# A change to a kernel

A Trainium2 kernel in Tile. Each change is traced through the code before it is run; then its result is given, and at the end why.

## The inputs

From the reference program:

~~~python
D_MODEL = 1024
BATCH = 1
SEQ = 1024
DEPTH = 2
N_MIXERS = 2
RMS_EPS = 1e-6
ROPE_THETA = 10000.0
Q_BLOCK = 128
MAX_POS_OFFSET = 4096
DA_HEADS = 8
DA_QK_DIM = 64
DA_V_DIM = 2 * DA_QK_DIM
DA_WIDTH = DA_HEADS * DA_V_DIM
MLA_HEADS = 8
MLA_Q_LORA = 384
MLA_KV_LORA = 256
MLA_NOPE = 128
MLA_ROPE = 64
MLA_V = 128
MLA_WIDTH = MLA_HEADS * MLA_V
MLA_IN = MLA_Q_LORA + MLA_KV_LORA + MLA_ROPE + MLA_WIDTH
kernel_name = "hybrid_diffattn_mla_adaln_encoder"
_drawn_inputs = setup_inputs
def setup_inputs(seed: int = 0) -> dict:
    key = jax.random.key(seed)
    ks = jax.random.split(key, 24)
    f32 = jnp.float32
    nrm = lambda k, shape, fan_in: jax.random.normal(k, shape, f32) * (fan_in ** -0.5)
    gain = lambda k, n: 1.0 + 0.02 * jax.random.normal(k, (n,), f32)
    D = D_MODEL
    x = jax.random.normal(ks[0], (BATCH, SEQ, D), f32)
    c = jax.random.normal(ks[1], (BATCH, D), f32)
    offs = jax.random.randint(ks[2], (BATCH, 1), 0, MAX_POS_OFFSET, dtype=jnp.int32)
    positions = offs + jnp.arange(SEQ, dtype=jnp.int32)[None, :]
    return {
        "x": x,
        "c": c,
        "positions": positions,
        "ada_w0": nrm(ks[3], (D, 3 * D), D),
        "ada_b0": 0.02 * jax.random.normal(ks[4], (3 * D,), f32),
        "norm_g0": gain(ks[5], D),
        "w_in0": nrm(ks[6], (D, 4 * DA_WIDTH), D),
        "lam_q1": 0.1 * jax.random.normal(ks[7], (DA_QK_DIM,), f32),
        "lam_k1": 0.1 * jax.random.normal(ks[8], (DA_QK_DIM,), f32),
        "lam_q2": 0.1 * jax.random.normal(ks[9], (DA_QK_DIM,), f32),
        "lam_k2": 0.1 * jax.random.normal(ks[10], (DA_QK_DIM,), f32),
        "subln_g": gain(ks[11], DA_V_DIM),
        "w_out0": nrm(ks[12], (DA_WIDTH, D), DA_WIDTH),
        "ada_w1": nrm(ks[13], (D, 3 * D), D),
        "ada_b1": 0.02 * jax.random.normal(ks[14], (3 * D,), f32),
        "norm_g1": gain(ks[15], D),
        "w_in1": nrm(ks[16], (D, MLA_IN), D),
        "q_a_norm_g": gain(ks[17], MLA_Q_LORA),
        "w_q_b": nrm(ks[18], (MLA_Q_LORA, MLA_HEADS * (MLA_NOPE + MLA_ROPE)), MLA_Q_LORA),
        "kv_a_norm_g": gain(ks[19], MLA_KV_LORA),
        "w_kv_b": nrm(ks[20], (MLA_KV_LORA, MLA_HEADS * (MLA_NOPE + MLA_V)), MLA_KV_LORA),
        "w_out1": nrm(ks[21], (MLA_WIDTH, D), MLA_WIDTH),
        "final_norm_g": gain(ks[22], D),
    }
def setup_inputs(seed=0):
    import zlib
    import numpy as np
    out = dict(_drawn_inputs(seed))
    spreads = {}
    factors = {'ada_b0': 2.765,
     'norm_g0': 6.017,
     'lam_q1': 200.0,
     'lam_k1': 64.0,
     'lam_q2': 8.0,
     'lam_k2': 8.0,
     'subln_g': 6.983,
     'ada_b1': 4.924,
     'norm_g1': 8.0,
     'q_a_norm_g': 8.0,
     'kv_a_norm_g': 8.0,
     'final_norm_g': 19.962}
    for name, (base, spread) in spreads.items():
        noise = np.random.default_rng([zlib.crc32(name.encode()), seed]).standard_normal(out[name].shape)
        drawn = base * np.exp(spread * noise) if base else spread * noise
        out[name] = __import__('jax').numpy.asarray(drawn.astype(out[name].dtype))
    for name, factor in factors.items():
        out[name] = (out[name] * factor).astype(out[name].dtype)
    return out
~~~

## The kernel

This version passes the check below. Parts that the changes do not touch are left out, as marked.

~~~python
import math
from contextlib import ExitStack
import numpy as np
import concourse.bass as bass
import concourse.tile as tile
from concourse import mybir
from concourse._compat import with_exitstack
from concourse.masks import make_identity
F32 = mybir.dt.float32
F32R = mybir.dt.float32r
I32 = mybir.dt.int32
BF16 = mybir.dt.bfloat16
AF = mybir.ActivationFunctionType
ALU = mybir.AluOpType
AX = mybir.AxisListType
PSUM = bass.MemoryType.PSUM
DRAM = bass.MemoryType.DRAM
P = 128
D = 1024
T = 1024
NT = T // P
KT = D // P
HF = 512
NH = 8
QL = 384
KVL = 256
EPS = 1e-6
_W = [("c", KT), ("norm_g0", KT), ("ada_bsh0", KT), ("ada_bsc0", KT), ("norm_g1", KT), ("ada_bsh1", KT),
      ("ada_bsc1", KT), ("subln_g", 1), ("q_a_norm_g", 3), ("kv_a_norm_g", 2), ("inv", 1)]
VEC, NVEC = {}, 0
# ... lines 31 to 33 left out
DEF = 7
DEF1 = 0
FILL0 = ((1, 1, 1, 1, 1, 1), (1, 1, 1, 1, 1, 1))
PIN0 = ""
PIN7 = 1
FILL1 = ((1, 0, 1, 0), (0, 1, 0, 0)) * 4
PIN1 = ""
SPL1 = 2
Z_PRE = 8
PRE0 = (0,0,0,0,0,1,2,3)
PRE1 = (0, 0, 0, 0, 0, 1, 2, 2)
OW0 = (3, 3)
OP0 = (6, 4)
OW1 = (2, 4)
OP1 = (12, 4)
LAST = [((0, 1, 2, 3),), ((0, 1), (2,), (3,))]
Z_LAST = 2
G_WAIT = 4
ADA_B = 5
X1_AT = 6
WQ_AT = 6
TAB_AT = 8
H_ACT = ()
SQ = 0
HL_V = (0,)
SKEW1 = 3
X_ACT0 = (0, 2)
X_ACT1 = ()
ADA_FIRST = True
FIN_LAG = 1
SKEW = 2
# ... lines 65 to 67 left out
def f32v(ap):
    return ap.bitcast(F32)
@with_exitstack
def trunk(ctx: ExitStack, tc: tile.TileContext, A, out):
# ... lines 72 to 74 left out
        def __init__(self, eng, letter):
            self.eng, self.letter = eng, letter
        def __getattr__(self, name):
            op = getattr(self.eng, name)
            def call(*args, **kw):
                ins = op(*args, **kw)
                if self.letter in pinned:
                    tc.keep_in_program_order(ins)
                return ins
            return call
    SP = nc.sync
    PE, V, S, G = Eng(nc.tensor, "p"), Eng(nc.vector, "v"), Eng(nc.scalar, "s"), Eng(nc.gpsimd, "g")
    def pool(stack, name, bufs=1, side="left", space=None):
        kw = dict(name=name, bufs=bufs, reuse_waits="tile")
        if space is not None:
            kw["space"] = space
            if space == DRAM:
                kw.pop("reuse_waits")
        else:
            kw["side"] = side
        return stack.enter_context(tc.tile_pool(**kw))
    const = pool(ctx, "const")
    sm = pool(ctx, "sm", bufs=4)
    pst = ExitStack()
    ps = None
    NB = {}
    psa = pool(ctx, "psacc", bufs=1, space=PSUM)
    turn = 0
    def psum(name, **tags):
        nonlocal ps, turn
        pst.close()
        NB.clear()
        NB.update(tags)
        turn = 0
        ps = pool(pst, name, bufs=1, space=PSUM)
    def bank(tag, name, shape=None):
        nonlocal turn
        if tag == "acc":
            turn += 1
            if (turn - 1) % (2 + NB.get("accx", 0)) < 2:
                return psa.tile([P, HF], F32, name=name, tag="acc", bufs=2)
            tag = "accx"
        return ps.tile(shape or [P, HF], F32, name=name, tag=tag, bufs=NB[tag])
    dr = pool(ctx, "dr", bufs=1, space=DRAM)
    wst = pool(ctx, "wst", side="right")
    vS = [[dr.tile([4, 2, P, 2, 4, P], F32, name=f"vS{l}_{f}") for f in range(2)] for l in range(2)]
    oS = [dr.tile([NH, 2, P, HF], F32, name=f"oS{l}") for l in range(2)]
    x1S = dr.tile([NT, P, D], F32, name="x1S")
    zS = dr.tile([NH, 2, P, HF], F32, name="zS")
    gateS = [dr.tile([1, D], F32, name=f"gateS{l}") for l in range(2)]
    ident = const.tile([P, P], F32, name="ident")
    make_identity(nc, ident)
    ones = const.tile([P, P], F32, name="ones")
    V.memset(ones, 1.0)
    onesr = const.tile([P, 2], F32R, name="onesr")
    V.tensor_copy(onesr, ones[:, 0:2])
    cosT = const.tile([P, T], F32, name="cosT")
    sinT = const.tile([P, T], F32, name="sinT")
    vec = const.tile([P, NVEC], F32, name="vec")
    SP.dma_start(vec, A["vec"])
    def part(name):
        lo, n = VEC[name]
        return vec[:, lo : lo + n]
    csb = part("c")
    sc = const.tile([P, KT], F32, name="sc")
    et = sm.tile([P, KT], F32, name="et")
    S.activation(et, csb, AF.Exp, scale=-1.0)
    V.tensor_scalar(et, et, 1.0, None, op0=ALU.add)
    V.reciprocal(et, et)
    V.tensor_mul(sc, csb, et)
    mods = []
    for l in range(2):
        a_ = const.tile([P, KT], F32, name=f"moda{l}")
        b_ = const.tile([P, KT], F32, name=f"modb{l}")
        mods.append((part(f"norm_g{l}"), part(f"ada_bsh{l}"), part(f"ada_bsc{l}"), a_, b_))
    g8 = const.tile([P, 1], F32, name="g8")
    V.tensor_scalar(g8, part("subln_g"), 0.5 * (1.0 - LAM0), None, op0=ALU.mult)
    qag, kvg, inv = part("q_a_norm_g"), part("kv_a_norm_g"), part("inv")
    neglam = const.tile([P, 1], F32, name="neglam")
    def rsqrt(w, n, y=None):
        if y is None:
            y = sm.tile([P, n], F32, name="rq_y")
        t = sm.tile([P, n], F32, name="rq_t")
        V.tensor_scalar(y.bitcast(I32), w.bitcast(I32), -0.5, float(0x5F3759DF), op0=ALU.mult, op1=ALU.add)
        for _ in range(3):
            V.tensor_mul(t, w, y)
            V.scalar_tensor_tensor(out=t, in0=t, scalar=-0.5, in1=y, op0=ALU.mult, op1=ALU.mult)
            V.scalar_tensor_tensor(out=y, in0=t, scalar=1.5, in1=y, op0=ALU.add, op1=ALU.mult)
        return y
    def mm3(psum, ah, al, bh, bl, first, last):
        PE.matmul(psum, ah, bh, start=first, stop=False)
        PE.matmul(psum, ah, bl, start=False, stop=False)
        PE.matmul(psum, al, bh, start=False, stop=last)
    def load_strip(srcs, nks, wp=None, pair_of=None):
        hi, lo = [], []
        for src, nk in zip(srcs, nks):
            raw = wst.tile([P, HF], F32, name="wraw", tag="wraw", bufs=2)
            SP.dma_start(raw[:, : nk * P], src)
            n = nk * P
            if pair_of:
                h_, l_ = pair_of()
            else:
                h_ = (wp or wst).tile([P, HF], F32R, name="wh", tag="whl", bufs=4 if wp else 6)
                l_ = (wp or wst).tile([P, HF], F32R, name="wl", tag="whl", bufs=4 if wp else 6)
# ... lines 179 to 185 left out
    def strip_half(w, rhs, half):
        hi, lo = w
        acc = bank("acc", "acc")
        n = len(hi)
        for k in range(n):
            rh, rl = rhs[k][half]
            mm3(acc, hi[k], lo[k], rh, rl, k == 0, k == n - 1)
        return acc
    def gen_half(w, rhs, half, consume):
        hi, lo = w
        n = len(hi)
        for k in range(n):
            if k == 0:
                acc = bank("acc", "acc")
            rh, rl = rhs[k][half]
            mm3(acc, hi[k], lo[k], rh, rl, k == 0, k == n - 1)
            if k == n - 1:
                consume(acc)
            yield
    def gen_strips(items, w=None):
        w = w or items[0][0]()
        for i, (_, rhs, consume) in enumerate(items):
            nxt = None
            for half in range(2):
                if half == 1 and i + 1 < len(items):
                    nxt = items[i + 1][0]()
                yield from gen_half(w, rhs, half, lambda acc, half=half, consume=consume: consume(acc, half))
            w = nxt
    class Side:
        def __init__(self):
            self.q = []
        def add(self, *entries):
            self.q += entries
        def tick(self):
            if self.q:
                t = self.q.pop(0)
                if t:
                    t()
        def flush(self):
            while self.q:
                self.tick()
    side, side_n = Side(), Side()
    class Stream:
        def __init__(self, gen):
            self.gen = gen
            self.count = 0
        def step(self, n):
            for _ in range(n):
                if next(self.gen, self) is self:
                    return
                self.count += 1
                side.tick()
                side_n.tick()
    def rope(rp, acc, half, scale):
        cs = slice(half * HF, half * HF + HF)
        raw = rp.tile([P, HF], F32, name="rp_raw", tag="rp", bufs=6)
        sw = rp.tile([P, HF], F32, name="rp_sw", tag="rp", bufs=6)
        r = rp.tile([P, HF], F32, name="rp_r", tag="rp", bufs=6)
        if scale == 1.0:
            S.copy(raw, acc)
        else:
            S.mul(raw, acc, scale)
        for q in range(4):
            SP.dma_start(sw[q * 32 : q * 32 + 32], raw[(q ^ 1) * 32 : (q ^ 1) * 32 + 32])
        G.tensor_mul(r, raw, cosT[:, cs])
        G.tensor_mul(sw, sw, sinT[:, cs])
        def fin():
            V.tensor_add(r, r, sw)
            return r
        return fin
    def stack_k(t, r):
        V.tensor_copy(t[0:64, 0, :], r[0:64])
        V.tensor_copy(t[64:128, 1, :], r[64:128])
        G.tensor_sub(t[64:128, 0, :], r[0:64], f32v(t[0:64, 0, :]))
        G.tensor_sub(t[0:64, 1, :], r[64:128], f32v(t[64:128, 1, :]))
    def stack_q(qa, qb, r):
        V.tensor_copy(qa[0:64, 0, :], r[0:64])
        V.tensor_copy(qa[64:128, 1, :], r[64:128])
        G.tensor_sub(qb[0:64, 0, :], r[0:64], f32v(qa[0:64, 0, :]))
        G.tensor_sub(qb[64:128, 1, :], r[64:128], f32v(qa[64:128, 1, :]))
        for t in (qa, qb):
            SP.dma_start(f32v(t[64:128, 0, :]), f32v(t[0:64, 0, :]))
            SP.dma_start(f32v(t[0:64, 1, :]), f32v(t[64:128, 1, :]))
    def store_v(l, sp, acc, tt, fh):
        hi = sp.tile([P, HF], F32R, name="v_h", tag="vst", bufs=4)
        lo = sp.tile([P, HF], F32R, name="v_l", tag="vst", bufs=4)
        S.copy(hi, acc)
        V.tensor_sub(lo, acc, f32v(hi))
        th, tl = tt // 4, tt % 4
        for hl, t in ((0, hi), (1, lo)):
            SP.dma_start(
                vS[l][fh][:, th, :, hl, tl, :].rearrange("h p d -> p h d"),
                f32v(t).rearrange("p (h d) -> p h d", h=4),
            )
    def load_v(vp, l, h):
        vt = []
        for th in range(2):
            t = vp.tile([P, 2, 4, P], F32R, name="vt", tag="vt", bufs=3)
            SP.dma_start(f32v(t), vS[l][h // 4][h % 4, th])
            vt.append(t)
        return vt
    def transpose_p(p, pth, ptl, t, kh):
        tr = bank("tr", "tr", [P, 4, P])
        for j in range(4):
            kt = kh * 4 + j
            PE.transpose(tr[:, j, :], p[:, kt * P : (kt + 1) * P], ident)
        dst = slice(t * P, (t + 1) * P)
        S.copy(pth[kh][:, :, dst], tr)
        V.tensor_sub(ptl[kh][:, :, dst], tr, f32v(pth[kh][:, :, dst]))
    def pv(o_, vt, pth, ptl, kh):
        for j in range(4):
            mm3(o_, vt[kh][:, 0, j, :], vt[kh][:, 1, j, :], pth[kh][:, j, :], ptl[kh][:, j, :], kh + j == 0, kh * 4 + j == NT - 1)
    def alloc_pt(ap_):
        pth = [ap_.tile([P, 4, 2 * P], F32R, name="pth", tag="pt", bufs=6) for _ in range(2)]
        ptl = [ap_.tile([P, 4, 2 * P], F32R, name="ptl", tag="pt", bufs=6) for _ in range(2)]
        return pth, ptl
    def softmax_part(ap_, s_ps, zs):
        nm = sm.tile([P, 1], F32, name="nm")
        V.reduce_max(nm, s_ps, axis=AX.X, negate=True)
        e = ap_.tile([P, T], F32, name="e", tag="e", bufs=3)
        S.activation(e, s_ps, AF.Exp, bias=nm, scale=1.0, accum_out=zs)
        return e
    def bcast_rows(sp, y, tag, bufs):
        d_ = dr.tile([HF], F32, name="bc_d", tag="bcd", bufs=4)
        SP.dma_start(d_.rearrange("(p t) -> p t", p=P), y)
        b = sp.tile([P, HF], F32, name="bc_s", tag=tag, bufs=bufs)
        SP.dma_start(b, d_[None, :].to_broadcast([P, HF]))
        return b.rearrange("p (q t) -> p t q", t=4)
    def t3(ap_):
        return ap_.rearrange("p (t q) -> p t q", t=4)
    def mod_load(j, mp):
        wh = []
        for f in range(2):
            w_ = mp.tile([P, 4, 2 * P], F32, name="ada", tag="ada", bufs=ADA_B)
            SP.dma_start(w_, A["ada_ss0"][j, :, 4 * f : 4 * f + 4, :])
            wh.append(w_)
        return wh
    def mod_sum(wh, mp):
        acc = mp.tile([P, 2 * P], F32, name="adacc", tag="adacc", bufs=3)
        for k in range(KT):
            w_ = wh[k // 4][:, k % 4, :]
            if k == 0:
                i = V.tensor_scalar(acc, w_, sc[:, k : k + 1], None, op0=ALU.mult)
            else:
                i = V.scalar_tensor_tensor(out=acc, in0=w_, scalar=sc[:, k : k + 1], in1=acc, op0=ALU.mult, op1=ALU.add)
        return acc, i.ins
    def mod_fin(j, acc):
        g, bsh, bsc, a_, b_ = mods[0]
        pt = bank("m", "mps")
        for s in range(2):
            PE.matmul(pt[:, s : s + 1], acc[:, s * P : (s + 1) * P], ones[:, 0:1], start=True, stop=True)
        V.tensor_add(b_[:, j : j + 1], pt[:, 0:1], bsh[:, j : j + 1])
        V.tensor_scalar(a_[:, j : j + 1], pt[:, 1:2], bsc[:, j : j + 1], 1.0, op0=ALU.add, op1=ALU.add)
        V.tensor_mul(a_[:, j : j + 1], a_[:, j : j + 1], g[:, j : j + 1])
    def mod_acc(src, mp, nb=3):
        acc = mp.tile([P, D], F32, name="gacc", tag="gacc", bufs=1)
        for k in range(KT):
            w = mp.tile([P, D], F32, name="gw", tag="mw", bufs=nb)
            SP.dma_start(w, src[k])
            if k == 0:
                V.tensor_scalar(acc, w, sc[:, 0:1], None, op0=ALU.mult)
            else:
                V.scalar_tensor_tensor(out=acc, in0=w, scalar=sc[:, k : k + 1], in1=acc, op0=ALU.mult, op1=ALU.add)
        return acc
    def gen_mods(mp):
        g, bsh, bsc, a_, b_ = mods[1]
        for src, s in ((A["ada_g0"], 2), (A["ada_ss1"][0], 0), (A["ada_ss1"][1], 1)):
            for f in range(2):
                fs = slice(f * HF, (f + 1) * HF)
                acc = mp.tile([P, HF], F32, name="macc", tag="macc", bufs=1)
                for k in range(KT):
                    w = mp.tile([P, HF], F32, name="mw", tag="mw", bufs=2)
                    SP.dma_start(w, src[k][:, fs])
                    if k == 0:
                        V.tensor_scalar(acc, w, sc[:, 0:1], None, op0=ALU.mult)
                    else:
                        V.scalar_tensor_tensor(out=acc, in0=w, scalar=sc[:, k : k + 1], in1=acc, op0=ALU.mult, op1=ALU.add)
                    yield
                pt = bank("acc", "mps1")
                if s == 2:
                    row = mp.tile([1, HF], F32, name="grow", tag="mw", bufs=2)
                    SP.dma_start(row, A["ada_bg0"][:, fs])
                    PE.matmul(pt[0:1, :], ones[:, 0:1], acc, start=True, stop=True)
                    V.tensor_add(row, pt[0:1, :], row)
                    SP.dma_start(gateS[0][:, fs], row)
                else:
                    js = slice(f * 4, f * 4 + 4)
                    for j in range(4):
                        PE.matmul(pt[:, j : j + 1], acc[:, j * P : (j + 1) * P], ones[:, 0:1], start=True, stop=True)
                    if s == 0:
                        V.tensor_add(b_[:, js], pt[:, 0:4], bsh[:, js])
                    else:
                        V.tensor_add(a_[:, js], pt[:, 0:4], bsc[:, js])
                        V.scalar_tensor_tensor(out=a_[:, js], in0=a_[:, js], scalar=1.0, in1=g[:, js], op0=ALU.add, op1=ALU.mult)
                yield
    def mod_gate(l, mp, nb=3):
        acc = mod_acc(A[f"ada_g{l}"], mp, nb)
        row = mp.tile([1, D], F32, name="grow", tag="grow", bufs=1)
        SP.dma_start(row, A[f"ada_bg{l}"])
        for f in range(2):
            pt = bank("m", "gps")
            PE.matmul(pt[0:1, :], ones[:, 0:1], acc[:, f * HF : (f + 1) * HF], start=True, stop=True)
            V.tensor_add(row[:, f * HF : (f + 1) * HF], pt[0:1, :], row[:, f * HF : (f + 1) * HF])
        SP.dma_start(gateS[l], row)
    def norm_x(ss, xs, on_act=()):
        V.tensor_scalar(ss, ss, 1.0 / D, EPS, op0=ALU.mult, op1=ALU.add)
        y = rsqrt(ss, len(xs))
        for j, x_ in enumerate(xs):
            for piece in x_:
                if j in on_act:
                    S.mul(piece, piece, y[:, j : j + 1])
                else:
                    V.tensor_scalar(piece, piece, y[:, j : j + 1], None, op0=ALU.mult)
    def h_chunk(l, xn4, k, dst, hp, on_act=False, sub=G):
# ... lines 400 to 407 left out
        tmp = hp.tile([P, n, P], F32, name="h32", tag="h32", bufs=2)
# ... lines 409 to 416 left out
    h0 = [[(Hp.tile([P, HF], F32R, name=f"h0h{k}_{f}"), Hp.tile([P, HF], F32R, name=f"h0l{k}_{f}")) for f in range(2)] for k in range(KT)]
# ... lines 418 to 423 left out
    def load_x(half):
        xs = []
        for j in range(4):
            if half == 1 and j > 1:
                xs.append([wp.tile([P, HF], F32, name="xth", tag="rp", bufs=6) for _ in range(2)])
            else:
                xs.append([p1.tile([P, D], F32, name="xt", tag="xt", bufs=6)])
            for i, x_ in enumerate(xs[j]):
                n = D // len(xs[j])
                SP.dma_start(x_, A["x"][half * 4 + j, :, i * n : i * n + n])
        return xs
    def rms_x(xs, on_act):
        ss = sm.tile([P, 4], F32, name="xss")
        for j, x_ in enumerate(xs):
            for i, piece in enumerate(x_):
                junk = p1.tile([P, D], BF16, name="junk", tag="junk", bufs=1)
                dst = ss[:, j : j + 1] if i == 0 else sm.tile([P, 1], F32, name="xs2")
                S.activation(junk[:, : piece.shape[1]], piece, AF.Square, accum_out=dst)
                if i:
                    V.tensor_add(ss[:, j : j + 1], ss[:, j : j + 1], dst)
        norm_x(ss, xs, on_act)
    def load_wv(l, k, fh, src, eng=G):
        raw = p1b.tile([P, HF], F32, name="wvr", tag="wvr", bufs=2)
        SP.dma_start(raw, src)
        h_ = p1b.tile([P, HF], F32R, name="wvh", tag="wv", bufs=16)
        l_ = p1b.tile([P, HF], F32R, name="wvl", tag="wv", bufs=16)
        S.copy(h_, raw)
        eng.tensor_sub(l_, raw, f32v(h_))
        return h_, l_
    psum("ps1", accx=3, tr=2, m=1)
    posi = p1.tile([P, 256], I32, name="posi", tag="adacc", bufs=3)
# ... lines 455 to 457 left out
    ang = p1.tile([P, 256], F32, name="ang", tag="adacc", bufs=3)
    kk = p1.tile([P, 256], F32, name="kk", tag="adacc", bufs=3)
    V.tensor_copy(ang, posi)
    V.tensor_scalar(ang, ang, inv[:, 0:1], None, op0=ALU.mult)
    MAGIC = float(1.5 * 2 ** 23)
# ... lines 463 to 465 left out
    PI = float(np.float32(3.1415925))
# ... lines 467 to 469 left out
        V.scalar_tensor_tensor(out=ang, in0=kk, scalar=-C, in1=ang, op0=ALU.mult, op1=ALU.add)
    V.tensor_scalar(ang, ang, PI, -PI, op0=ALU.min, op1=ALU.max)
    nsin = p1.tile([P, 256], F32, name="nsin", tag="h32", bufs=2)
    S.activation(kk, ang, AF.Sin, scale=0.5)
    S.activation(nsin, ang, AF.Sin, scale=-1.0)
# ... lines 475 to 477 left out
    tabS = [dr.tile([4, 32, 256], F32, name=f"tabS{i}") for i in range(3)]
    for d_, s_ in zip(tabS, (kk, nsin, ang)):
        SP.dma_start(d_.rearrange("b p t -> (b p) t"), s_)
    def load_tables():
        for g in range(4):
            for d_, s_ in ((cosT, tabS[0]), (sinT, tabS[1 + g % 2])):
                SP.dma_start(d_[g * 32 : g * 32 + 32].rearrange("p (b t) -> p b t", b=4), s_.rearrange("b p t -> p b t"))
# ... lines 485 to 488 left out
    def ada_pair():
        t = p1.tile([P, 2, HF], F32R, name="wq0", tag="ada", bufs=ADA_B)
        return t[:, 0, :], t[:, 1, :]
# ... lines 492 to 515 left out
        for tt in range(4):
# ... lines 517 to 521 left out
    for tt in range(4):
# ... lines 523 to 534 left out
    for tt in range(4):
        store_v(0, p1b, vacc[tt], 4 + tt, 0)
    def v0_tile(tt, fh, wv):
        half, tl = tt // 4, tt % 4
        acc = bank("acc", "vps")
        c_ = slice(tl * P, (tl + 1) * P)
        for k in range(KT):
            hh, hl = h0[k][half]
            mm3(acc, hh[:, c_], hl[:, c_], wv[k][0], wv[k][1], k == 0, k == KT - 1)
        store_v(0, p1b, acc, tt, fh)
    KS, QS, GZ = {}, {}, {}
    def k_done(h):
        def f(acc, half):
            fin = rope(wp, acc, half, 1.0)
            def g():
                t = a0a.tile([P, 2, HF], F32R, name="ks", tag="ks", bufs=4)
                stack_k(t, fin())
                KS.setdefault(h, [None, None])[half] = t
            side.add(*[None] * DEF, g)
        return f
    def q_done(h):
        def f(acc, half):
            fin = rope(wp, acc, half, SC0)
            def g():
                qa = a0a.tile([P, 2, HF], F32R, name="qa", tag="qs", bufs=4)
                qb = a0a.tile([P, 2, HF], F32R, name="qb", tag="qs", bufs=4)
                stack_q(qa, qb, fin())
                QS.setdefault(h, [None, None])[half] = qa, qb
            side.add(*[None] * DEF, g)
        return f
    def silu_gate(tp, acc, scale):
        th = tp.tile([P, HF], F32, name="zth", tag="rp", bufs=6)
        gz = wst.tile([P, HF], F32, name="gz", tag="gz", bufs=3)
        S.activation(th, acc, AF.Tanh, scale=0.5)
        S.mul(gz, acc, scale)
        V.scalar_tensor_tensor(out=gz, in0=th, scalar=1.0, in1=gz, op0=ALU.add, op1=ALU.mult)
        return gz
    def z_done(h):
        def f(acc, half):
            GZ.setdefault(h, [None, None])[half] = silu_gate(wp, acc, g8[:, 0:1])
        return f
    def strip0(kind, h):
        return lambda: load_strip([A["w_s0"][kind, h, f] for f in range(2)], [4, 4])
# ... lines 578 to 592 left out
    lam4 = p1b.tile([P, 4, 64], F32, name="lam4", tag="lam", bufs=1)
    SP.dma_start(lam4, A["lam"].to_broadcast([P, 4, 64]))
    lp = sm.tile([P, 2], F32, name="lp")
# ... lines 596 to 599 left out
    V.tensor_sub(neglam, lp[:, 1:2], lp[:, 0:1])
    V.tensor_scalar(neglam, neglam, -LAM0, None, op0=ALU.add)
    side.flush()
    turn = 0
    stream0.step(Z_PRE)
    for tt in range(8):
        v0_tile(tt, 1, wv1)
    st1b.close()
    st2b = ExitStack()
# ... lines 609 to 611 left out
    def finish(o, y, gz, l, h, half, dst, ap_, dgs):
        if dst is None:
# ... lines 614 to 617 left out
            return
        rb = bank("m", "rb")
        for j in range(4):
            js = slice(j * P, (j + 1) * P)
            V.tensor_scalar(dgs[:, js], ident, y[:, j : j + 1], None, op0=ALU.mult)
            PE.matmul(rb[:, js], ones, dgs[:, js], start=True, stop=True)
        V.tensor_mul(o, o, rb)
# ... lines 625 to 628 left out
    def subln(o, sq, zz, half, h, dst):
        S.activation(sq, o, AF.Square)
        split = dst is None and SQ
        if split:
            sh = a0b.tile([P, HF], F32R, name="sqh", tag="osq", bufs=4)
# ... lines 634 to 636 left out
        def rest():
            pt = bank("acc" if dst is None else "tr", "ssq")
            for j in range(4):
                js = slice(j * P, (j + 1) * P)
                if split:
                    PE.matmul(pt[:, 2 * j : 2 * j + 2], sh[:, js], onesr, start=True, stop=False)
# ... lines 643 to 645 left out
            def factors():
                w = sm.tile([P, 4], F32, name="sl_w")
                fin = sm.tile([P, 4], F32, name="sl_f")
                V.scalar_tensor_tensor(out=w, in0=zz, scalar=EPS, in1=zz, op0=ALU.mult, op1=ALU.mult)
                V.scalar_tensor_tensor(out=w, in0=pt[:, 0:8:2] if split else pt[:, 0:4], scalar=1.0 / P, in1=w, op0=ALU.mult, op1=ALU.add)
                V.tensor_scalar(fin, w, 3.0e38, None, op0=ALU.is_le)
                V.tensor_scalar(w, w, 3.0e38, None, op0=ALU.min)
                y = rsqrt(w, 4)
                V.tensor_mul(y, y, fin)
                finish(o, y, GZ[h][half], 0, h, half, dst, a0b if dst is None else None, sq)
# ... lines 656 to 660 left out
    class Tail:
        def __init__(self, qp, t, e, zz, c):
            self.qp, self.t, self.e, self.zz, self.c = qp, t, e, zz, c
            self.mate = tails[1]
        def turn(self, kh):
            if kh == 0:
                self.pt = alloc_pt(self.c["pool"]) if self.t == 0 else self.mate.pt
                self.mate = None
            transpose_p(self.e, *self.pt, self.t, kh)
        def pv(self, kh):
# ... lines 671 to 673 left out
            if kh == 0:
                if qp == 0:
                    c["vt"] = load_v(c["pool"], c["l"], c["h"])
                if qp % 2 == 0:
                    c["o_"] = bank("pv", "pv")
                    c["open"](qp // 2)
            cs = slice((qp % 2) * 256, (qp % 2) * 256 + 256)
            pv(c["o_"][:, cs], c["vt"], *self.pt, kh)
            if kh == 1 and qp % 2 == 1:
                c["close"](qp // 2, c["o_"], self.zz)
    tails, hooks = [None, None], []
    def run_tails():
        prev, last = tails
        if prev:
            prev.turn(1)
            prev.pv(0)
            prev.pv(1)
        for kh in range(2):
            last.turn(kh)
        for kh in range(2):
            last.pv(kh)
        tails[:] = [None, None]
# ... lines 696 to 710 left out
    def attn0(h, fills, extra=None, late=None):
        def close(half, o_, zz):
            if late and half == 1:
                ctx_["late"] = late(o_, zz)
                return
            o = a0b.tile([P, HF], F32, name="o", tag="o", bufs=2)
            sq = a0b.tile([P, HF], F32, name="osq", tag="osq", bufs=4)
            S.copy(o, o_)
            subln(o, sq, zz, half, h, None)
        ctx_ = dict(pool=a0b, l=0, h=h, open=lambda half: None, close=close)
        for qp in range(4):
            half = qp // 2
            if qp % 2 == 0:
                zz = sm.tile([P, 4], F32, name="zz")
            for t in range(2):
                ti = (qp * 2 + t) % 4
                ql = slice(ti * P, (ti + 1) * P)
                zs = [zz[:, ti : ti + 1], sm.tile([P, 1], F32, name="z1")]
                es = []
                fl = fills(qp * 2 + t)
                def fill(i):
                    if fl[i]:
                        stream0.step(fl[i])
                def scores(c):
                    s_ps = bank("sc", "s", [P, T])
                    qa, qb = QS[h][half]
                    for src, fst in ((qa, True), (qb, False)):
                        for kc in range(2):
                            PE.matmul(s_ps[:, kc * HF : (kc + 1) * HF], src[:, c, ql], KS[h][kc][:, c, :], start=fst, stop=not fst)
                    es.append(softmax_part(a0b, s_ps, zs[c]))
# ... lines 741 to 748 left out
                V.reciprocal(z1, z1)
                V.scalar_tensor_tensor(out=z1, in0=z0, scalar=neglam[:, 0:1], in1=z1, op0=ALU.mult, op1=ALU.mult)
                V.scalar_tensor_tensor(out=e1, in0=e1, scalar=z1[:, 0:1], in1=e0, op0=ALU.mult, op1=ALU.add)
                fill(2)
                after_scores(fill, 3)
# ... lines 754 to 767 left out
    def load_ot(l, dst, src):
        hi, lo = dst
        SP.dma_start(f32v(lo), src)
        S.copy(hi, f32v(lo))
        G.tensor_sub(lo, f32v(lo), f32v(hi))
        return hi, lo
    class OutW:
        def __init__(self, l, pre, npre, nraw):
            self.l, self.pre, self.npre, self.nraw, self.late, self.nlate = l, pre, npre, nraw, None, 0
            self.gb = pre.tile([P, D], F32, name="gb", tag="gb", bufs=1)
            SP.dma_start(self.gb, gateS[l].to_broadcast([P, D]))
        def load(self, f, h, spare=False):
            early = h < self.npre
            nb = 2 * self.npre if early else self.nlate
            wpool, tag = (self.pre if early else self.late), "wo"
            if spare:
                wpool, tag, nb = wst, "whl", 6
            raw = self.pre.tile([P, HF], F32, name="wor", tag="wor", bufs=self.nraw)
            SP.dma_start(raw, A[f"w_out{self.l}"][f, h])
            hi = wpool.tile([P, HF], F32R, name="woh", tag=tag, bufs=nb)
            lo = wpool.tile([P, HF], F32R, name="wol", tag=tag, bufs=nb)
            S.copy(hi, raw)
            G.tensor_sub(lo, raw, f32v(hi))
            return hi, lo
    def mm_o(acc, OT, W, h, gi, i):
        oh, ol = OT[h][gi]
        c_ = slice(i * P, (i + 1) * P)
        mm3(acc, oh[:, c_], ol[:, c_], W[h][0], W[h][1], h == 0, h == NH - 1)
    class Pre:
        def __init__(self, OT, W0):
            self.OT, self.W0, self.accs, self.n = OT, W0, [], 0
        def step(self):
            if not self.accs:
                self.accs = [bank("acc", "oacc") for _ in range(2)]
            for i in range(2):
                mm_o(self.accs[i], self.OT, self.W0, self.n, 0, i)
            self.n += 1
    def out_proj(OT, ow, W0, pre, wpool, xpool, nlate, nx, xsrc, tile_done, group_done):
        nonlocal turn
        ow.late, ow.nlate = wpool, nlate
        for gi in range(2):
            fulls = []
            for i in range(4):
                full = xpool.tile([P, D], F32, name="xfull", tag="xfull", bufs=nx)
                SP.dma_start(full, xsrc[gi * 4 + i])
                fulls.append(full)
            for f in range(2):
                fs = slice(f * HF, (f + 1) * HF)
                first = gi == f == 0
                accs = list(pre.accs) if first else []
                if first:
                    turn = len(accs)
                accs += [bank("acc", "oacc") for _ in range(4 - len(accs))]
                W = []
                for h in range(NH):
                    W.append(W0[h] if first and h < len(W0) else ow.load(f, h))
                last = gi == 1 and f == 1
                def resid(i):
                    y = wpool.tile([P, HF], F32, name="oy", tag="oy", bufs=2)
                    V.tensor_mul(y, accs[i], ow.gb[:, fs])
                    V.tensor_add(fulls[i][:, fs], fulls[i][:, fs], y)
                    if f == 1:
                        tile_done(gi * 4 + i, fulls[i])
                if last:
                    for tiles in LAST[ow.l]:
                        for h in range(NH):
                            for i in tiles:
                                mm_o(accs[i], OT, W, h, gi, i)
                            if h % 2 or len(tiles) == 4:
                                side.tick()
                        for i in tiles:
                            resid(i)
                else:
                    for h in range(NH):
                        for i in range(2 if first and h < pre.n else 0, 4):
                            mm_o(accs[i], OT, W, h, gi, i)
                        side.tick()
                    for i in range(4):
                        resid(i)
            group_done(gi, fulls)
    def tok_norm(wpool, full):
        ss = sm.tile([P, 1], F32, name="tss")
        junk = wpool.tile([P, D], BF16, name="tjunk", tag="tjunk", bufs=1)
        S.activation(junk, full, AF.Square, accum_out=ss)
        V.tensor_scalar(ss, ss, 1.0 / D, EPS, op0=ALU.mult, op1=ALU.add)
        return rsqrt(ss, 1)
    stX, stO = ExitStack(), ExitStack()
    xp = None
    def xt2k(name):
        return xp.tile([P, HF], F32R, name=name, tag="x", bufs=16)
    def pair(pl, name):
        return pl.tile([P, HF], F32R, name=name + "h"), pl.tile([P, HF], F32R, name=name + "l")
    def extra0(i):
        nonlocal xp, ow
        if i < Z_LAST:
            return
        if i == Z_LAST:
            stream0.step(99)
# ... lines 866 to 869 left out
            xp = pool(stX, "xp", side="right")
            OT.extend([(xt2k("oth0"), xt2k("otl0")), None] for _ in range(NH))
            op = pool(stO, "OT0", side="right")
            for h in EARLY:
                OT[h][1] = pair(op, f"ot{h}_")
            o7.append(op.tile([P, HF], F32, name="o7"))
            o7.append(op.tile([P, HF], F32, name="sq7"))
            pw = pool(stO, "pw0", side="right")
            ow = OutW(0, pw, *OW0)
            ot = [lambda h=h: load_ot(0, OT[h][0], oS[0][h, 0]) for h in range(NH - 1)]
            todo.extend(pre_plan(ot, lambda h: W0.append(ow.load(0, h, h >= OW0[0])), OW0[0] + 3))
        for _ in range(-(-len(todo) // max(1, 7 - i))):
            todo.pop(0)()
        for _ in range(PRE0[i]):
            pre0.step()
    def pre_plan(ot, loadw, nw):
        plan = []
        for h in range(len(ot)):
            plan.append(ot[h])
            if h < nw:
                plan.append(lambda h=h: loadw(h))
        return plan
    EARLY = (0, 1, 2, NH - 1)
    OT, W0, o7, todo, ow = [], [], [], [], None
    pre0 = Pre(OT, W0)
    def late0(o_, zz):
        o, sq = o7
        S.copy(o, o_)
        return lambda: subln(o, sq, zz, 1, NH - 1, OT[NH - 1][1])
    tail0 = attn0(NH - 1, lambda i: FILL0[i % 2] if i < Z_LAST else (0, 0, 0, 0, 0, 0), extra0, late0)
    pinned.clear()
    load_ot(0, OT[NH - 1][0], oS[0][NH - 1, 0])
    st2b.close()
    st2a.close()
    kpp = pool(ctx, "kpp")
    KP = [kpp.tile([P, HF], F32R, name=f"kps{f}") for f in range(2)]
    psum("ps3", accx=3, tr=2, m=1)
    sth = ExitStack()
    h1p = pool(sth, "h1")
    h1 = [[pair(h1p, f"h1_{k}"), None] for k in range(KT)]
    st3x = ExitStack()
    p3x = pool(st3x, "p3x")
    st3 = ExitStack()
    p3 = pool(st3, "p3")
    for h in range(3, NH - 1):
        OT[h][1] = pair(p3, f"ot{h}_")
    ss1 = [sm.tile([P, 4], F32, name="ss1") for _ in range(2)]
    def done0(tt, full):
        SP.dma_start(x1S[tt], full)
        junk = p3.tile([P, D], BF16, name="tjunk", tag="tjunk", bufs=1)
        S.activation(junk, full, AF.Square, accum_out=ss1[tt // 4][:, tt % 4 : tt % 4 + 1])
    w4 = []
    def strip1(i, wpool=None):
        return load_strip([A["w_s1"][i, f] for f in range(2)], [4, 4], wpool)
    def group0(gi, fulls):
        fulls = [[x_] for x_ in fulls]
        norm_x(ss1[gi], fulls)
        def chunk(k):
            if gi == 1:
                h1[k][1] = xt2k("h1h"), xt2k("h1l")
            h_chunk(1, fulls, k, h1[k][gi], p3x)
        if gi == 0:
            side.add(*[None] * G_WAIT)
        side.add(*[lambda k=k: chunk(k) for k in range(KT)])
        if gi == 0:
            side.add(lambda: w4.append(strip1(0)), None, lambda: w4.append(strip1(1, h1p)))
    side.add(None, None, tail0, *[lambda h=h: load_ot(0, OT[h][1], oS[0][h, 1]) for h in range(NH - 1)])
    out_proj(OT, ow, W0, pre0, p3, p3x, *OP0, [A["x"][tt] for tt in range(NT)], done0, group0)
    st3.close()
    stO.close()
    stC = ExitStack()
    cqp = pool(stC, "cq", side="right")
    CQ = [[(cqp.tile([P, HF], F32R, name=f"cqh{k}_{f}"), cqp.tile([P, HF], F32R, name=f"cql{k}_{f}")) for f in range(2)] for k in range(3)]
    CK = [[(cqp.tile([P, HF], F32R, name=f"ckh{k}_{f}"), cqp.tile([P, HF], F32R, name=f"ckl{k}_{f}")) for f in range(2)] for k in range(2)]
# ... lines 944 to 948 left out
    def kp_half(half, acc):
        fin = rope(wp, acc, half, 1.0)
        def g():
            r = fin()
            hi = lr.tile([P, HF], F32R, name="kp_h", tag="kp_h", bufs=1)
            V.tensor_copy(hi, r)
            V.tensor_copy(KP[half][0:64], r[0:64])
            V.tensor_sub(KP[half][64:128], r[64:128], f32v(hi[64:128]))
        return g
    def lora(idx, dst, gvec, width, ws=None, first=None):
# ... lines 959 to 961 left out
        def put(i, half, acc):
            t = lr.tile([P, HF], F32, name="craw", tag="craw", bufs=6)
            S.copy(t, acc)
            craw[i][half] = t
            if i == 0:
                sums[half] = lr.tile([P, HF], F32, name="csum", tag="csum", bufs=2)
                S.activation(sums[half], acc, AF.Square)
            else:
                s2 = lr.tile([P, HF], F32, name="csq", tag="csq", bufs=1)
                S.activation(s2, acc, AF.Square)
                V.tensor_add(sums[half], sums[half], s2)
        for i, si in enumerate(idx):
            w = strip1(si) if i or ws is None else ws
            for half in range(2):
                if (i, half) == (0, 0) and first:
# ... lines 977 to 979 left out
        for half in range(2):
            pt = bank("tr", "cps", [P, 4, P])
            for j in range(4):
                PE.matmul(pt[:, 0, j : j + 1], sums[half][:, j * P : (j + 1) * P], ones[:, 0:1], start=True, stop=True)
            wv = sm.tile([P, 4], F32, name="c_w")
            V.tensor_scalar(wv, pt[:, 0, 0:4], 1.0 / width, EPS, op0=ALU.mult, op1=ALU.add)
            y = rsqrt(wv, 4)
            rb = bcast_rows(lr, y, "cbc", 1)
            for i in range(n):
                t = craw[i][half]
                V.scalar_tensor_tensor(out=t3(t), in0=t3(t), scalar=gvec[:, i : i + 1], in1=rb, op0=ALU.mult, op1=ALU.mult)
                hi, lo = dst[i][half]
                S.copy(hi, t)
                G.tensor_sub(lo, t, f32v(hi))
    def first_halves(put):
        g0 = kp_half(0, strip_half(w4[0], h1, 0))
        for _ in gen_half(w4[1], h1, 0, put):
            side.tick()
        side.flush()
        st3x.close()
        g0()
        kp_half(1, strip_half(w4[0], h1, 1))()
# ... lines 1002 to 1012 left out
    for fh in range(2):
        for k in range(2):
            raw = p4.tile([P, HF], F32, name="wvr", tag="wvr", bufs=2)
            SP.dma_start(raw, A["w_v1"][k, fh])
            h_ = p4.tile([P, HF], F32R, name="wvh", tag="wv1", bufs=4)
            l_ = p4.tile([P, HF], F32R, name="wvl", tag="wv1", bufs=4)
            V.tensor_copy(h_, raw)
            G.tensor_sub(l_, raw, f32v(h_))
            wk[k][fh] = (h_, l_)
        for tt in range(NT):
            acc = bank("acc", "vps")
            c_ = slice((tt % 4) * P, (tt % 4 + 1) * P)
            for k in range(2):
                ch, cl = CK[k][tt // 4]
                mm3(acc, ch[:, c_], cl[:, c_], wk[k][fh][0], wk[k][fh][1], k == 0, k == 1)
            store_v(1, p4, acc, tt, fh)
    st4.close()
    sth.close()
    st5 = ExitStack()
    ap = pool(st5, "attn1")
    KN, QN, QP = {}, {}, {}
    def kn_done(h):
        def f(acc, half):
            hi, lo = xt2k("kn_h"), xt2k("kn_l")
            S.copy(hi, acc)
            V.tensor_sub(lo, acc, f32v(hi))
            KN.setdefault(h, [None, None])[half] = (hi, lo)
        return f
    def qn_done(h):
        def f(acc, half):
            hi, lo = xt2k("qn_h"), xt2k("qn_l")
            S.mul(hi, acc, SC1)
            V.scalar_tensor_tensor(out=lo, in0=acc, scalar=SC1, in1=f32v(hi), op0=ALU.mult, op1=ALU.subtract)
            QN.setdefault(h, [None, None])[half] = (hi, lo)
        return f
    def qp_done(h):
        def f(acc, half):
            fin = rope(wp, acc, half, SC1)
            def g():
                qa = ap.tile([P, 2, HF], F32R, name="qpa", tag="qps", bufs=4)
                qb = ap.tile([P, 2, HF], F32R, name="qpb", tag="qps", bufs=4)
                stack_q(qa, qb, fin())
                QP.setdefault(h, [None, None])[half] = qa, qb
            side.add(*[None] * DEF1, g)
        return f
    def strip_l1(name, i, nk):
        return lambda: load_strip([A[name][i]], [nk])
# ... lines 1060 to 1068 left out
    def attn1(h, fills, extra=None, late=None):
        c = h % 2
        def open_(half):
            ctx_["gz"] = wst.tile([P, HF], F32, name="gz1", tag="gz", bufs=3)
            SP.dma_start(ctx_["gz"], zS[h, half])
        def close(half, o_, zz):
            if late and half == 1:
                ctx_["late"] = late(o_, zz, ctx_["gz"])
                return
            o = ap.tile([P, HF], F32, name="o1", tag="o", bufs=2)
            S.copy(o, o_)
            V.reciprocal(zz, zz)
            finish(o, zz, ctx_["gz"], 1, h, half, None, ap, None)
        ctx_ = dict(pool=ap, l=1, h=h, open=open_, close=close)
        for qp in range(4):
            half = qp // 2
            if qp % 2 == 0:
                zz = sm.tile([P, 4], F32, name="zz1")
            for t in range(2):
                ti = (qp * 2 + t) % 4
                ql = slice(ti * P, (ti + 1) * P)
                fl = fills(qp * 2 + t)
                def fill(i):
                    if fl[i]:
                        stream1.step(fl[i])
                s_ps = bank("sc", "s1", [P, T])
                qh, qlo = QN[h][half]
                qa, qb = QP[h - c][half]
# ... lines 1097 to 1128 left out
    o7 = [op.tile([P, HF], F32, name="o17"), op.tile([P, HF], F32, name="dg17")]
    pw = pool(stO, "pw1", side="right")
    ow = OutW(1, pw, *OW1)
    W0 = []
    pre1 = Pre(OT1, W0)
    ot = [lambda h=h: load_ot(1, OT1[h][0], oS[1][h, 0]) for h in range(NH - 1)]
    todo = pre_plan(ot, lambda h: W0.append(ow.load(0, h, h >= OW1[0])), OW1[0] + 3)
    def extra1(i):
        for _ in range(-(-len(todo) // max(1, 7 - i))):
            todo.pop(0)()
        for _ in range(PRE1[i]):
            pre1.step()
    def late1(o_, zz, gz):
        o, dgs = o7
        S.copy(o, o_)
        def f():
            V.reciprocal(zz, zz)
            finish(o, zz, gz, 1, NH - 1, 1, OT1[NH - 1][1], None, dgs)
        return f
    tail1 = attn1(NH - 1, lambda i: (0, 0, 0, 0), extra1, late1)
    pinned.clear()
    load_ot(1, OT1[NH - 1][0], oS[1][NH - 1, 0])
    st5.close()
    psum("ps6", accx=5, m=1)
    st6 = ExitStack()
    p6 = pool(st6, "p6")
    for h in range(NH - 1):
        OT1[h][1] = pair(p6, f"o1b{h}")
    side.add(None, None, tail1, *[lambda h=h: load_ot(1, OT1[h][1], oS[1][h, 1]) for h in range(NH - 1)])
    fg = p6.tile([P, D], F32, name="fg")
    SP.dma_start(fg, A["final_norm_g"].to_broadcast([P, D]))
    def done1(tt, full):
        y = tok_norm(p6, full)
        V.scalar_tensor_tensor(out=full, in0=full, scalar=y[:, 0:1], in1=fg, op0=ALU.mult, op1=ALU.mult)
        SP.dma_start(out[tt], full)
    out_proj(OT1, ow, W0, pre1, p6, p6, *OP1, [x1S[tt] for tt in range(NT)], done1, lambda gi, fulls: None)
    st6.close()
    stO.close()
    stX.close()
    pst.close()
_ROPE_INV = (10000.0 ** (-np.arange(32) / 32)).astype(np.float32)
def layout(inputs):
    I = {k: np.asarray(v) for k, v in inputs.items()}
    ca = np.ascontiguousarray
    A = {}
    def cols(v, n):
        return ca(v.reshape(n, P).T)
    def strips(w, nk):
        n = w.shape[1] // P
        return ca(w.reshape(nk, P, n, P).transpose(2, 1, 0, 3)).reshape(n, P, nk * P)
    def half_strips(w):
        n = w.shape[1] // P
        return ca(w.reshape(2, 4, P, n, P).transpose(3, 0, 2, 1, 4)).reshape(n, 2, P, HF)
    def kf(w):
        nk = w.shape[0] // P
        return ca(w.reshape(nk, P, 2, HF).transpose(0, 2, 1, 3))
    A["x"] = ca(I["x"].reshape(NT, P, D))
    small = {"c": cols(I["c"].reshape(-1), KT)}
    A["pos"] = ca(np.repeat(I["positions"].reshape(4, 256), 32, axis=0))
    for l in range(2):
        w = I[f"ada_w{l}"]
        if l == 0:
            ss = w[:, : 2 * D].reshape(KT, P, 2, KT, P).transpose(3, 1, 0, 2, 4)
            A["ada_ss0"] = ca(ss).reshape(KT, P, KT, 2 * P)
        else:
            A["ada_ss1"] = ca(w[:, : 2 * D].reshape(KT, P, 2, D).transpose(2, 0, 1, 3))
# ... lines 1195 to 1209 left out
    small["inv"] = ca(np.tile(_ROPE_INV, 4).reshape(P, 1))
# ... lines 1211 to 1222 left out
def kernel(**inputs):
# ... lines 1224 to 1226 left out
    A = layout(inputs)
    arrays, aps = {}, {}
    for name, a in A.items():
        arrays[f"in_{name}"] = a
        aps[name] = nc.dram_tensor(f"in_{name}", a.shape, mybir.dt.from_np(a.dtype), kind="ExternalInput").ap()
    out = nc.dram_tensor("out_y", (NT, P, D), F32, kind="ExternalOutput").ap()
# ... lines 1233 to 1237 left out
~~~

## The check

Each version is built for the chip and then run in the instruction-level simulator with its race detector on. The run must end, and the outputs must be finite and agree with the reference within bounds. A version can fail by a data race, a semaphore race, a deadlock, NaN or inf, wrong values, a read of memory that it has not written, or a refusal by the build. The simulator fills memory that was never written with NaN and refuses most reads of bytes that still belong to an earlier tile. Tile gives a tile its slot at its first write; tiles of one tag take their slots in the order in which the code first writes them, while other ready work may be reordered; a deadlock over slots is found when the kernel is built. The race detector takes semaphore waits and drains, with what follows from them, as order. Queue order serves between TensorE's matmuls and transposes, except in the row-tile case below; on another engine it does not order a compute instruction's write after an earlier compute instruction's read, whatever the distance. It also counts as data races, when nothing orders them, two engines on one PSUM bank and 32-partition quadrant, reads included; two matmuls from different row tiles of one tiling mode into one bank and quadrant; and two Pool instructions in which different Q7 cores both read or both write the same 16 partitions, the cores being counted from each operand's start partition. A wait on an engine's compute instruction covers its earlier compute instructions. Most reads of SBUF or PSUM bytes last written under another tensor's name are refused, padding included.

## Change 1, to the kernel above

~~~diff
--- before.py
+++ after.py
@@ -46,7 +46,7 @@
 OP0 = (6, 4)
 OW1 = (2, 4)
 OP1 = (12, 4)
-LAST = [((0, 1, 2, 3),), ((0, 1), (2,), (3,))]
+LAST = [(((0, 1, 2, 3), 0, HF),), (((0, 1), 0, HF), ((2,), 0, HF), ((3,), 0, 256), ((3,), 256, HF))]
 Z_LAST = 2
 G_WAIT = 4
 ADA_B = 5
@@ -160,6 +160,13 @@
             V.tensor_mul(t, w, y)
             V.scalar_tensor_tensor(out=t, in0=t, scalar=-0.5, in1=y, op0=ALU.mult, op1=ALU.mult)
             V.scalar_tensor_tensor(out=y, in0=t, scalar=1.5, in1=y, op0=ALU.add, op1=ALU.mult)
+        return y
+    def rsqrt8k(w):
+        y, u = sm.tile([P, 1], F32, name="rq_y"), sm.tile([P, 1], F32, name="rq_t")
+        V.tensor_scalar(y.bitcast(I32), w.bitcast(I32), -0.5, float(0x5F3759DF), op0=ALU.mult, op1=ALU.add)
+        for c in (3.0, 12.0, 768.0):
+            V.tensor_scalar(u, w, y[:, 0:1], y[:, 0:1], op0=ALU.mult, op1=ALU.mult)
+            V.scalar_tensor_tensor(out=y, in0=u, scalar=-c, in1=y, op0=ALU.add, op1=ALU.mult)
         return y
     def mm3(psum, ah, al, bh, bl, first, last):
         PE.matmul(psum, ah, bh, start=first, stop=False)
@@ -789,10 +796,10 @@
             S.copy(hi, raw)
             G.tensor_sub(lo, raw, f32v(hi))
             return hi, lo
-    def mm_o(acc, OT, W, h, gi, i):
+    def mm_o(acc, OT, W, h, gi, i, n=slice(0, HF)):
         oh, ol = OT[h][gi]
         c_ = slice(i * P, (i + 1) * P)
-        mm3(acc, oh[:, c_], ol[:, c_], W[h][0], W[h][1], h == 0, h == NH - 1)
+        mm3(acc[:, n], oh[:, c_], ol[:, c_], W[h][0][:, n], W[h][1][:, n], h == 0, h == NH - 1)
     class Pre:
         def __init__(self, OT, W0):
             self.OT, self.W0, self.accs, self.n = OT, W0, [], 0
@@ -822,21 +829,24 @@
                 for h in range(NH):
                     W.append(W0[h] if first and h < len(W0) else ow.load(f, h))
                 last = gi == 1 and f == 1
-                def resid(i):
+                def resid(i, a=0, b=HF, acc=None):
                     y = wpool.tile([P, HF], F32, name="oy", tag="oy", bufs=2)
-                    V.tensor_mul(y, accs[i], ow.gb[:, fs])
-                    V.tensor_add(fulls[i][:, fs], fulls[i][:, fs], y)
-                    if f == 1:
-                        tile_done(gi * 4 + i, fulls[i])
+                    cs = slice(f * HF + a, f * HF + b)
+                    V.tensor_mul(y[:, a:b], (acc or accs[i])[:, a:b], ow.gb[:, cs])
+                    V.tensor_add(fulls[i][:, cs], fulls[i][:, cs], y[:, a:b])
+                    tile_done(gi * 4 + i, fulls[i], cs.start, cs.stop)
                 if last:
-                    for tiles in LAST[ow.l]:
+                    for tiles, a, b in LAST[ow.l]:
+                        part = None
+                        if a:
+                            part = bank("acc", "oaccb")
                         for h in range(NH):
                             for i in tiles:
-                                mm_o(accs[i], OT, W, h, gi, i)
+                                mm_o(part or accs[i], OT, W, h, gi, i, slice(a, b))
                             if h % 2 or len(tiles) == 4:
                                 side.tick()
                         for i in tiles:
-                            resid(i)
+                            resid(i, a, b, part)
                 else:
                     for h in range(NH):
                         for i in range(2 if first and h < pre.n else 0, 4):
@@ -845,12 +855,6 @@
                     for i in range(4):
                         resid(i)
             group_done(gi, fulls)
-    def tok_norm(wpool, full):
-        ss = sm.tile([P, 1], F32, name="tss")
-        junk = wpool.tile([P, D], BF16, name="tjunk", tag="tjunk", bufs=1)
-        S.activation(junk, full, AF.Square, accum_out=ss)
-        V.tensor_scalar(ss, ss, 1.0 / D, EPS, op0=ALU.mult, op1=ALU.add)
-        return rsqrt(ss, 1)
     stX, stO = ExitStack(), ExitStack()
     xp = None
     def xt2k(name):
@@ -914,7 +918,9 @@
     for h in range(3, NH - 1):
         OT[h][1] = pair(p3, f"ot{h}_")
     ss1 = [sm.tile([P, 4], F32, name="ss1") for _ in range(2)]
-    def done0(tt, full):
+    def done0(tt, full, a, b):
+        if b < D:
+            return
         SP.dma_start(x1S[tt], full)
         junk = p3.tile([P, D], BF16, name="tjunk", tag="tjunk", bufs=1)
         S.activation(junk, full, AF.Square, accum_out=ss1[tt // 4][:, tt % 4 : tt % 4 + 1])
@@ -1157,10 +1163,25 @@
     side.add(None, None, tail1, *[lambda h=h: load_ot(1, OT1[h][1], oS[1][h, 1]) for h in range(NH - 1)])
     fg = p6.tile([P, D], F32, name="fg")
     SP.dma_start(fg, A["final_norm_g"].to_broadcast([P, D]))
-    def done1(tt, full):
-        y = tok_norm(p6, full)
-        V.scalar_tensor_tensor(out=full, in0=full, scalar=y[:, 0:1], in1=fg, op0=ALU.mult, op1=ALU.mult)
-        SP.dma_start(out[tt], full)
+    G.tensor_scalar(fg, fg, -1.0 / 8192, None, op0=ALU.mult)
+    w_ = {}
+    def done1(tt, full, a, b):
+        ss = sm.tile([P, 1], F32, name="tss")
+        junk = p6.tile([P, HF], BF16, name="tjunk", tag="tjunk", bufs=1)
+        S.activation(junk[:, : b - a], full[:, a:b], AF.Square, accum_out=ss)
+        w = sm.tile([P, 1], F32, name="tsw")
+        if a == 0:
+            V.tensor_scalar(w, ss, 1.0 / D, EPS, op0=ALU.mult, op1=ALU.add)
+            G.tensor_mul(full[:, a:b], full[:, a:b], fg[:, a:b])
+        else:
+            V.scalar_tensor_tensor(out=w, in0=ss, scalar=1.0 / D, in1=w_[tt], op0=ALU.mult, op1=ALU.add)
+        w_[tt] = w
+        if b == D:
+            y = rsqrt8k(w)[:, 0:1]
+            V.scalar_tensor_tensor(out=full[:, HF:], in0=full[:, HF:], scalar=y, in1=fg[:, HF:], op0=ALU.mult, op1=ALU.mult)
+            S.mul(full[:, :HF], full[:, :HF], y)
+            SP.dma_start(out[tt][:, HF:], full[:, HF:])
+            SP.dma_start(out[tt][:, :HF], full[:, :HF])
     out_proj(OT1, ow, W0, pre1, p6, p6, *OP1, [x1S[tt] for tt in range(NT)], done1, lambda gi, fulls: None)
     st6.close()
     stO.close()
~~~

### Trace

1. Hunks in order.
 - `LAST` entries become `(tiles, a, b)`. Layer 1 splits tile 3 into columns 0..256 and 256..512.
 - `rsqrt8k` is new: two `[P, 1]` tiles from `sm`, tags `rq_y` and `rq_t`, and a sign-flipping Newton chain.
 - `mm_o` gains a column slice `n` on the PSUM output and both weight operands.
 - `resid` takes `a, b, acc` and calls `tile_done` for both values of `f`. The last group may take one more bank, `oaccb`.
 - `tok_norm` is removed.
 - `done0` returns early when `b < D`.
 - `done1` is rewritten: `fg` is scaled by -1/8192 on Pool, statistics are taken per column piece, `w_[tt]` is carried between calls, and the output goes out in two DMAs.

2. `LAST`, values by hand. Layer 0 has one entry, `((0,1,2,3), 0, 512)`, so the loop unpacks tiles (0,1,2,3) as before. `len(tiles) == 4` still holds, so `side.tick()` runs for each h. Layer 1 gives (0,1) with 0..512, (2,) with 0..512, (3,) with 0..256, and (3,) with 256..512. Every column of every tile is covered once. Side ticks in layer 1 go up by four, which is harmless because `tick` tests `if self.q`.

3. `rsqrt8k` arithmetic. Let r = w^-0.5 and y0 ≈ r. With c=3, u = w·y² ≈ 1 and y = (1-3)·r = -2r. With c=12, u ≈ 4 and y = (4-12)(-2r) = 16r. With c=768, u ≈ 256 and y = (256-768)·16r = -8192r. Since `fg` holds g·(-1/8192), the product is g·r. Each step is Newton's step scaled, so the accuracy matches three plain steps. Both pointer scalars are fp32 `[P, 1]`, so their dtypes agree. The values are right.

4. `mm_o` with a slice. For (3, 0, 256), matmuls with `start` at h=0 write accs[3] columns 0..256. Could the second part's `start=True` at h=0 clear the first part's bits in the same bank? It uses `part = bank("acc", "oaccb")`, another tile and so another bank; `if a:` is true for a=256. The two groups are separate.

5. Banks in `ps6`: accx=5, m=1, and psacc 2, total 8. `turn` starts at `len(accs)` for the first group. Groups take turns 0..3, 4..7, 8..11, 12..15, and `part` takes turn 16. Modulo 7, 12..15 give 5, 6, 0, 1, so accx, accx, acc, acc, and 16 gives 2, accx. The accx turns are 2-6, 9-13, 16. Turn 16 is the eleventh and reuses the slot of turn 9, whose `resid` precedes it in code and waits for nothing from `part`. No cycle arises here.

6. `resid` columns. For f=1, a=256, b=512: cs = 768..1024, y[:, 256:512], part[:, 256:512] and gb[:, 768:1024] all have width 256. The `oy` slot is only read where it was written. `tensor_mul` takes one PSUM input, which is legal on VectorE.

7. `done0`. For f=0, b = 512 < 1024, so it returns. For f=1, b = 1024, so it does the old work. Layer 0 is unchanged in effect.

8. `done1`, calls in order for gi=0. At f=0, `resid(0..3)` calls `done1(tt, full, 0, 512)` for tt = 0, 1, 2, 3. Each runs `w = sm.tile([P, 1], F32, name="tsw")` and, as a == 0, writes it by `V.tensor_scalar(w, ss, ...)`. Then `w_[tt] = w`. `sm = pool(ctx, "sm", bufs=4)` sets four slots for that tag, with no `bufs=` on the tile. After four calls all four `tsw` slots are held by w_[0], w_[1], w_[2] and w_[3].

9. Does anything release one before the next `tsw` is written? The calls at f=1 start with tt=0, a=512, b=1024. A fifth `tsw` is created and first written by `V.scalar_tensor_tensor(out=w, in0=ss, scalar=1.0 / D, in1=w_[tt], ...)`. Its `in1` is w_[0]. So this one instruction is the first write of tile five and also the last access of tile one.

10. Slots in numbers: slot 0 = w_[0], slot 1 = w_[1], slot 2 = w_[2], slot 3 = w_[3]. Tile five needs a slot at that write. A slot is freed once all accessors of its tile are done. Slot 0's accessors include this very instruction. Slots 1 to 3 have pending readers in the f=1 calls for tt = 1, 2, 3, whose own `tsw` outputs come after tile five in the tag's order and so cannot be written earlier. All four slots wait on instructions that wait for tile five. No reordering of other ready work changes this.

11. Could the tag be something other than the name? If the variable name served, the tag would be `w`, still one tag for all these tiles and still four slots. Could the f=1 call of tile 0 come before the f=0 call of tile 3? The loops `for f in range(2)` around `for i in range(4): resid(i)` say no. The cycle of step 10 therefore stands.

12. The neighbouring tag `tss`: each `ss` is written by the Square and read by the one following V instruction. Four slots turn over freely. `rq_y` in `rsqrt8k` is read last by the `S.mul`, also finished within the call.

13. `junk`, now `[P, HF]` BF16 with one slot, is written only, at widths up to 512. `b - a` is at most 512.

14. Pool work: `G.tensor_scalar(fg, ...)` and `G.tensor_mul(full[:, 0:512], ...)` touch SBUF only, so the engine may run them. The in-place multiply follows the Square read of the same columns and precedes `S.mul`; these are tile accesses for which Tile places the waits. It runs only at a == 0, so columns 0..512 are multiplied by fg once, and columns 512..1024 by the V instruction.

15. For tile 7 in gi=1, the pieces are 0..512, 512..768, 768..1024. The mean sums three pieces, and EPS enters once at a == 0. The final write happens at b == 1024. The values would be right if it ran.

16. Output DMAs cover 512..1024 and 0..512 of `out[tt]`, disjoint. The scores, halves and tail0 or tail1 parts left out (`attn1`, `finish`) do not use `tsw` in the printed lines and cannot free its slots.

17. Weighing. Arithmetic, banks and column slices hold. The one fault is certain on every schedule: five `tsw` tiles are needed while the tag has four slots, and the fifth is first written by the reader of the first. It comes up during slot allocation at build, before any value is computed. The forecast is a deadlock over slots.

Verdict before the run: it deadlocks (chance of passing: 3 in 100).

### Result

The version deadlocked.

~~~text
DeadlockException: Deadlock detected!
Tile xfull_14133 (needed by I-14134, InstDMACopy from kernel.py::819) is waiting for a slot of tag 'xfull' (without tag= or offset=, a tile's tag is its name) of pool 'p6' (bufs=4); all of that tag's slots are held by xfull_13736, xfull_13738, xfull_13740, xfull_13742.
Tile tsw_14055 (needed by I-14056, InstTensorScalarPtr from kernel.py::80) is waiting for a slot of tag 'tsw' (without tag= or offset=, a tile's tag is its name) of pool 'sm' (bufs=4); all of that tag's slots are held by tsw_13865, tsw_13874, tsw_13883, tsw_13892.
Tile oy_14307 (needed by I-14308, InstTensorTensor from kernel.py::80) is waiting for a slot of tag 'oy' (without tag= or offset=, a tile's tag is its name) of pool 'p6' (bufs=2); all of that tag's slots are held by oy_14289, oy_14298.
If the tiles on a line above must be live at the same time, raise bufs= for their tag or give some of them another tag.
  line 1254, in kernel: with tile.TileContext(nc) as tc:
~~~

## Trying a fix

Step 10 found this fault. The message's second line fits it: tsw_14055 is the fifth tile, and tsw_13865, tsw_13874, tsw_13883 and tsw_13892 fill the tag's four slots of `sm`. The xfull and oy lines wait behind it. Updating `w_[tt]` in place removes the fifth tile.

~~~diff
--- before.py
+++ after.py
@@ -1170,5 +1170,5 @@
         junk = p6.tile([P, HF], BF16, name="tjunk", tag="tjunk", bufs=1)
         S.activation(junk[:, : b - a], full[:, a:b], AF.Square, accum_out=ss)
-        w = sm.tile([P, 1], F32, name="tsw")
+        w = w_[tt] if a else sm.tile([P, 1], F32, name="tsw")
         if a == 0:
             V.tensor_scalar(w, ss, 1.0 / D, EPS, op0=ALU.mult, op1=ALU.add)
~~~

Each token tile now has one `tsw`, so four are live per group. The first one of gi=1 needs only the finish of tile 0, which is earlier in the code. The same-index in-place add keeps the sum, and no SBUF is added. The remaining risk is a second fault that the deadlock hid, such as a race in the split bank or the Pool multiply; the traced dependencies make that unlikely. Chance of passing: 89 in 100.

The patched version passed the check.

The run confirms that updating one `tsw` per tile in place cures the fault, and that nothing hidden behind the deadlock fails the check; the patched version was not run on a chip. All of the change stays. The next group's `tsw` tiles have no spare slot, but its four `xfull` tiles already wait for the earlier group's stores, so no overlap is given up. No other printed place needs mending.

## Why change 1 failed

Tile gives a slot at a tile's first write, and in code order within a tag; both come from the check's statement. An instruction that makes the first write of one tile and the last read of another needs both slots at once, so a tag cannot serve it when every slot holds a carried value whose last read is in this instruction or in one that waits for it. An in-place update needs no new slot. Before the change these lines were protected because `tok_norm` made its sum and used it up inside one call, so no such sum lived from f=0 to f=1.

On a chip. The build stops while the instructions are being ordered, so no program exists and nothing reaches a chip.

The trace in hindsight. The forecast was right, and by the real cause. Steps 8 to 10 decided it, and they hold. Recounted: turns 12 to 15 modulo 7 give 5, 6, 0, 1; turn 16 gives 2, the eleventh accx. The Newton chain gives -2r, 16r, -8192r. Layer 1 gains four side ticks, 12 to 16. The message settles step 11's doubt: the tag is the tile's name, `tsw`. Step 16 touched left-out lines only to set them aside. That the values are right (steps 3 and 15) is backed by the patched version, which keeps that arithmetic and passed.

To carry over. When a change carries a per-tile value from one pass of a loop to a later pass, count how many such tiles are live before the first is consumed and compare with the tag's `bufs`. Count the new tile as well when its first write reads the old one.
